# A change to a kernel

A Trainium2 kernel in raw Bass. Each change is traced through the code before it is run; then its result is given, and at the end why.

## The inputs

From the reference program:

~~~python
D_MODEL = 1024
BATCH = 1
SEQ = 512
DEPTH = 1
D_MIX = D_MODEL
HEAD_DIM = 64
D_ATTN = D_MIX // 2
N_HEADS = D_ATTN // HEAD_DIM
D_CONV = D_MIX - D_ATTN
D_IN = 3 * D_ATTN + 2 * D_CONV
CONV_WIDTH = 31
DILATED_BRANCHES = ((128, 1), (512, 4), (2048, 16))
ATTN_BLOCK = 128
N_GROUPS = 4
EXPERTS_PER_GROUP = 8
N_EXPERTS = N_GROUPS * EXPERTS_PER_GROUP
TOP_K_INNER = 2
D_EXPERT = D_MODEL // 2
MOE_BLOCK = 256
NORM_EPS = 1e-6
N_MOD = 6
CHUNK = 64
Q_BLOCK = 128
N_META = 16
SB_HEADS = 8
SB_HEAD_DIM = 64
GLA_HEADS = 4
GLA_HEAD_DK = 128
GLA_HEAD_DV = 256
GATE_RANK = 16
GATE_TAU = 16.0
D_FF = 2816
CONV_W = 3
N_BRANCHES = 2
EPS = 1e-6
SB_WIDTH = SB_HEADS * SB_HEAD_DIM
GLA_K_WIDTH = GLA_HEADS * GLA_HEAD_DK
GLA_V_WIDTH = GLA_HEADS * GLA_HEAD_DV
IN_WIDTHS = (SB_WIDTH, SB_WIDTH, SB_WIDTH, GLA_K_WIDTH, GLA_K_WIDTH, GLA_V_WIDTH, GLA_V_WIDTH, GATE_RANK, N_BRANCHES * D_MODEL)
_drawn_inputs = setup_inputs
def setup_inputs(seed=0):
    out = dict(first_inputs(seed))
    for name, value in second_inputs(seed + 1).items():
        if name != "x":
            out[name + "_2"] = value
    return out
def setup_inputs(seed=0):
    import zlib
    import numpy as np
    out = dict(_drawn_inputs(seed))
    spreads = {}
    factors = {'b_mod': 2.709,
     'g_norm1': 5.246,
     'conv_b': 8.0,
     'conv_ln_g': 7.401,
     'conv_ln_b': 7.242,
     'g_norm2': 3.135,
     'b_router_group': 8.0,
     'b_router_expert': 7.546,
     'gla_head_norm_2': 4.907,
     'norm_mix_post_2': 3.483,
     'norm_ffn_pre_2': 3.2,
     'conv_b_2': 5.098,
     'norm_ffn_post_2': 4.93}
    for name, (base, spread) in spreads.items():
        noise = np.random.default_rng([zlib.crc32(name.encode()), seed]).standard_normal(out[name].shape)
        drawn = base * np.exp(spread * noise) if base else spread * noise
        out[name] = __import__('jax').numpy.asarray(drawn.astype(out[name].dtype))
    for name, factor in factors.items():
        out[name] = (out[name] * factor).astype(out[name].dtype)
    return out
~~~

## The kernel

This version passes the check below. Parts that the changes do not touch are left out, as marked.

~~~python
import math
from contextlib import ExitStack
import concourse.bass as bass
from concourse import mybir
ALU = mybir.AluOpType
ACT = mybir.ActivationFunctionType
F32 = mybir.dt.float32
I32 = mybir.dt.int32
F32R = mybir.dt.float32r
U32 = mybir.dt.uint32
AX_X = mybir.AxisListType.X
P = 128
D = 1024
KT = D // P
SEQ = 512
TT = SEQ // P
META = 16
L2 = SEQ + META
HALF = L2 // 2
# ... lines 20 to 23 left out
HEADS, HD = 8, 64
# ... lines 25 to 31 left out
GH, DK, DV = 4, 128, 256
# ... lines 33 to 44 left out
def columns_chunk(w, c0, width=512):
# ... lines 46 to 49 left out
def build_program(nc, a, out):
    ctx = ExitStack()
    with ctx:
        fixed = 24070
        fixed_mem = ctx.enter_context(nc.sbuf_tensor("fixed", [P, fixed], F32))
        psum = ctx.enter_context(nc.psum_tensor("psum", [P, 8, 512], F32))
# ... lines 56 to 67 left out
        before = region(P)
        upto = region(P)
        future = region(P)
# ... lines 71 to 98 left out
        with nc.sbuf_tensor("first_block_memory", [P, 14576], F32) as arena:
# ... lines 100 to 119 left out
        with nc.sbuf_tensor("linear_memory", [P, 14410], F32) as arena:
# ... lines 121 to 126 left out
        g["xP"] = ctx.enter_context(nc.sbuf_tensor("mix_parts", [P, 2, KT, L2], F32R))[:, :, :, :]
        g["arena"] = ctx.enter_context(nc.sbuf_tensor("mix_memory", [P, 5960], F32))
# ... lines 129 to 132 left out
def col(g, name):
    at = 0
# ... lines 135 to 139 left out
MOD_SLOTS, COLUMN_SLOTS = 2, 4
def first_weights(g):
    w = g["a"]["w_in"][0]
    chunks, pieces = [], []
# ... lines 144 to 159 left out
class Mods:
    def __init__(self, g, arrived, column_arrived):
        at = RAW_SLOTS * RAW
# ... lines 163 to 172 left out
    def load(self, sp, c):
# ... lines 174 to 176 left out
        dst, src = columns_chunk(self.w, 512 * c)(self.slots[c % MOD_SLOTS])
# ... lines 178 to 185 left out
    step(dve.scalar_tensor_tensor(out=acc, in0=w[:, k, :], scalar=g["csil"][:, k:k + 1], in1=acc,
                                  op0=ALU.mult, op1=ALU.add))
# ... lines 188 to 200 left out
def input_projection(g):
    nc, a, psum, arena = g["nc"], g["a"], g["psum"], g["arena"]
# ... lines 203 to 235 left out
    with ExitStack() as cx:
# ... lines 237 to 245 left out
        ready, taken = sem("projection_in_psum"), sem("projection_taken")
        zeroed, dve_step, gated = sem("pads_zeroed"), sem("p1_dve_step"), sem("gated")
# ... lines 248 to 332 left out
        def _(act):
            def normed_row(k):
# ... lines 335 to 338 left out
                act.activation(hTP[:, 0, k, :], psum[:, 4 + k % 4, :], ACT.Identity, bias=modc[:, k:k + 1],
                               scale=A[:, k:k + 1]).then_inc(h_high, 1)
            def take(n):
                act.wait_ge(ready, n + 1)
                src, m = psum[:, n % 4 if n < 16 else 4 + n % 4, :], n % 4
                if n < 4:
                    act.activation(uT[:, m, TAPS - 1:TAPS - 1 + SEQ], src, ACT.Copy).then_inc(taken, 1)
                elif n < 8:
                    act.activation(y[:, m, :], src, ACT.Sigmoid).then_inc(taken, 1)
                elif n < 12:
                    act.activation(qT[:, m, :], src, ACT.Copy, scale=HD ** -0.5).then_inc(taken, 1)
                elif n < 16:
                    act.activation(kT[:, m, :], src, ACT.Copy).then_inc(taken, 1)
                else:
                    act.activation(v[:, m, :], src, ACT.Copy).then_inc(taken, 1)
            def spread_taps(s):
                steps = len(range(s, TAPS, SHIFTS))
                for c in range(P // GROUP):
                    act.activation(w4[GROUP * s:GROUP * s + GROUP, :, 0:steps, c],
                                   taps[GROUP * c:GROUP * c + GROUP, :, s::SHIFTS], ACT.Copy).then_inc(spread, 1)
            r = 0
            act.dma_start(c_rows[0:KT, :], a["c"].rearrange("a (k p) -> (a k) p", p=P)).then_inc(c_in, 16)
            for name, k in COLS:
                src = a[name].rearrange("a (k p) -> (a k) p", p=P)
                act.dma_start(rows1[r:r + k, :], src).then_inc(params, 16)
# ... lines 364 to 379 left out
            act.activation(g["cols1"], psum[:, COLS_BANK, 0:N_COLS], ACT.Copy).then_inc(cols_sb, 1)
            act.activation(bias_cols, psum[:, COLS_BANK, N_COLS:N1], ACT.Copy).then_inc(cols_sb, 1)
            act.activation(g["convw"], psum[:, COLS_BANK, N1:N1 + N2], ACT.Copy).then_inc(cols_sb, 1)
            act.activation(g["convw2"], psum[:, COLS_BANK, N1 + N2:N1 + N2 + N3], ACT.Copy).then_inc(cols_sb, 1)
# ... lines 384 to 386 left out
            act.activation(mod_rows, psum[:, MOD_BANK, :], ACT.Copy).then_inc(rows_sb, 1)
# ... lines 388 to 392 left out
            act.wait_ge(zeroed, 4)
# ... lines 394 to 399 left out
        def _(dve):
# ... lines 401 to 458 left out
            dve.wait_ge(zeroed, 2)
# ... lines 460 to 496 left out
        last = pe.transpose(g["psum"][:, 4 + k % 4, t * P:(t + 1) * P], g["xn"][:, t, k * P:(k + 1) * P], g["ident"])
    return last
def idle_products(g, pe, bank, count):
    for _ in range(count):
# ... lines 501 to 510 left out
def attention_and_conv(g):
    nc, a, psum, arena = g["nc"], g["a"], g["psum"], g["arena"]
    late, modacc = g["late"], g["modacc"]
    qT, kT, v, uT, y = g["qT"], g["kT"], g["v"], g["uT"], g["y"]
# ... lines 515 to 529 left out
    S_BANK, T_BANK, O_BANK, L_BANK, C_BANK, M_BANK = 0, 2, 4, 5, 6, 7
# ... lines 531 to 533 left out
    with ExitStack() as cx:
# ... lines 535 to 545 left out
        def _(pe):
            def scores(s):
                pair, i = divmod(s, TT)
                if s:
                    pe.wait_ge(s_sb, 2 * s)
                n = (i + 1) * P
                for r in range(2):
                    row = slice(HD * r, HD * r + HD)
                    pe.matmul(psum[:, S_BANK + r, 0:n], qT[row, pair, i * P:n], kT[row, pair, 0:n],
                              start=True, stop=True).then_inc(s_ps, 1)
# ... lines 556 to 629 left out
        def _(act):
# ... lines 631 to 636 left out
            def take_probs(s):
# ... lines 638 to 640 left out
                for r in range(2):
                    act.wait_ge(pt_ps, 2 * s + r + 1)
                    act.activation(PT[pair % 2][:, r, 0:i + 1, i * P:(i + 1) * P],
                                   psum[:, T_BANK + r, 0:(i + 1) * P].rearrange("p (j n) -> p j n", j=i + 1), ACT.Copy).then_inc(pt_sb, 1)
# ... lines 645 to 647 left out
            def mod_rows(i):
                row, half = divmod(i, 2)
                out, src = modacc[:, 2048 + 512 * i:2560 + 512 * i], psum[:, S_BANK + half, :]
                if row in (1, 2):
                    act.wait_ge(rows_ps, 2 * row + 2)
                    out = modacc[:, 2048 + D * row:2048 + D * row + D].rearrange("p (k n) -> p n k", k=KT)[:, 64 * half:64 * half + 64, :]
                    src = src.rearrange("p (n k) -> p n k", k=KT)
                else:
                    act.wait_ge(rows_ps, i + 1)
                act.activation(out, src, ACT.Copy).then_inc(rows_sb, 1)
# ... lines 658 to 678 left out
        def _(dve):
# ... lines 680 to 689 left out
            def scores(s):
                pair, i = divmod(s, TT)
                n = (i + 1) * P
                off = SEQ - n
                if s >= 3:
                    dve.wait_ge(pt_ps, 2 * s - 4)
                for r in range(2):
                    u = 2 * s + r
                    dve.wait_ge(s_ps, u + 1)
                    dve.tensor_tensor(sc[:, s % 3, r, 0:n], bias[:, (2 * pair + r) % 4, off:], psum[:, S_BANK + r, 0:n],
                                      ALU.add).then_inc(s_sb, 1)
                for r in range(2):
                    u = 2 * s + r
                    dve.wait_ge(s_sb, u + 1)
                    dve.tensor_reduce(nmax[:, u:u + 1], sc[:, s % 3, r, 0:n], AX_X, ALU.max, negate=True).then_inc(mx, 1)
# ... lines 705 to 732 left out
        def _(sp):
            zero_rows = zero_stores(g, sp)
            shift_tile(g, sp, 1)
            for n in range(2):
                dst, src = columns_chunk(a["w_out"][0], 512 * n)(g["wout"][n])
                sp.dma_start(dst, src).then_inc(g["wout_in"][n], 16)
# ... lines 739 to 741 left out
def output_and_routing(g, sem, dma_sem):
    nc, a, psum, late, dram = g["nc"], g["a"], g["psum"], g["late"], g["dram"]
# ... lines 744 to 776 left out
    both, earlier, where = tiles(EXPERTS), tiles(EXPERTS), tiles(EXPERTS)
# ... lines 778 to 785 left out
    ready, taken = sem("mix_in_psum"), sem("mix_taken")
# ... lines 787 to 797 left out
    def route_sync(sp):
# ... lines 799 to 805 left out
        for i, (sem, count) in enumerate(((ready, 2 * TT - 1), (ready, 2 * TT), (h2s, 2 * TT), (h2_low, TT), (r_ps, TT)), 2):
# ... lines 807 to 875 left out
    def route_act(act):
        act.wait_ge(vr, 1)
        act.activation(deviation, variance, ACT.Sqrt).then_inc(rt, 1)
        for m in range(CM):
            act.wait_ge(z_ok, m + 1)
            act.activation(y[:, m, :], y[:, m, :], ACT.Silu, bias=col(g, "conv_ln_b")[:, m:m + 1],
                           scale=col(g, "conv_ln_g")[:, m:m + 1]).then_inc(conv_out, 1)
        act.wait_ge(eps_ok, 1)
        for t in range(TT):
# ... lines 885 to 887 left out
            act.activation(rstd[:, t:t + 1], ss[:, t:t + 1], ACT.Sqrt, bias=eps_col, scale=1.0 / D).then_inc(root, 1)
            for half in range(2):
                act.wait_ge(t_ps, 2 * t + half + 1)
                act.activation(h2T[:, 4 * half:4 * half + 4, t * P:(t + 1) * P],
                               psum[:, 4 + half, :].rearrange("p (k n) -> p k n", k=4), ACT.Copy).then_inc(t_sb, 1)
            act.activation(h2P[:, 0, t, :], h2[:, t, :], ACT.Copy).then_inc(h2_high, 1)
# ... lines 894 to 899 left out
    def route_dve(dve, choose_rows):
        step = Steps(dve, dstep)
# ... lines 902 to 923 left out
        def choose(t):
# ... lines 925 to 928 left out
            row = logits[:, t, :]
# ... lines 930 to 958 left out
        step(dve.scalar_tensor_tensor(out=sc2.rearrange("p (k n) -> p k n", k=KT), in0=sc2.rearrange("p (k n) -> p k n", k=KT),
                                      scalar=1.0, in1=strided(g2, KT), op0=ALU.add, op1=ALU.mult))
# ... lines 961 to 989 left out
        step(dve.scalar_tensor_tensor(out=over, in0=ranks, scalar=BR - 0.5, in1=shift.unsqueeze(1).to_broadcast([P, TT, EXPERTS]),
                                      op0=ALU.is_ge, op1=ALU.mult))
# ... lines 992 to 996 left out
        step(dve.scalar_tensor_tensor(out=by_choice(place), in0=chosen.rearrange("p t k -> p k t"), scalar=float(BR),
                                      in1=by_choice(dest_at), op0=ALU.mult, op1=ALU.add))
# ... lines 999 to 1038 left out
def experts(g):
    nc, psum, dram, late, arena = g["nc"], g["psum"], g["dram"], g["late"], g["arena"]
# ... lines 1041 to 1050 left out
    BX, BG, BU, BH, BY = 0, 2, 3, 4, 5
    half = lambda h: slice(BR * h, BR * h + BR)
# ... lines 1053 to 1065 left out
    with ExitStack() as cx:
# ... lines 1067 to 1123 left out
        def _(pe):
            def select(s, u, part):
                bank = BX + u % 2
# ... lines 1127 to 1201 left out
        def _(act):
            def take_x(s, i, u):
                act.wait_ge(x_ps, s + 1)
                act.activation(xT[:, i, 2 * u:2 * u + 2, :], psum[:, BX + u % 2, :].rearrange("p (k n) -> p k n", k=2),
                               ACT.Copy).then_inc(xt_ok, 1)
# ... lines 1207 to 1289 left out
RAW_SLOTS, RAW = 3, 2048
PIECE2 = 1024
W_SLOTS = 4
class Parts:
    def __init__(self, g, chunks, pieces, arrived, high_ok, low_ok):
        self.ring = g["ring"].rearrange("p s n -> p (s n)")
        self.chunks, self.pieces, self.arrived = chunks, pieces, arrived
        self.high_ok, self.low_ok = high_ok, low_ok
        self.issued, self.done, self.weights, self.spare = 0, {}, None, None
        self.last = [max(p for p, piece in enumerate(pieces) if piece[0] == c) for c in range(len(chunks))]
    def raw(self, c):
        at = (c % RAW_SLOTS) * RAW
        return self.ring[:, at:at + RAW]
    def load_until(self, sp, n):
        while self.issued < n:
# ... lines 1305 to 1307 left out
            dst, src = self.chunks[c](self.raw(c))
            sp.dma_start(dst, src).then_inc(self.arrived[c % RAW_SLOTS], 16)
            self.issued += 1
    def slot(self, p, part):
        where = self.pieces[p][2]
        if where >= W_SLOTS:
            at = 2 * (where - W_SLOTS)
# ... lines 1315 to 1317 left out
        c, cut, _, _, shape = self.pieces[p]
# ... lines 1319 to 1329 left out
    def high(self, act, p):
        if p >= len(self.pieces):
            return
        c, _, _, before, _ = self.pieces[p]
        act.wait_ge(self.arrived[c % RAW_SLOTS], 16 * (c // RAW_SLOTS + 1))
        if before in self.done:
            sem, value = self.done[before]
            act.wait_ge(sem, value)
        raw, out = self.views(p, 0)
        act.activation(out, raw, ACT.Copy).then_inc(self.high_ok, 1)
# ... lines 1340 to 1344 left out
        _, out = self.views(p, 1)
# ... lines 1346 to 1348 left out
def columns(w, c0, width=256):
# ... lines 1350 to 1358 left out
def later_weights(g):
    a = g["a"]
    w_in, merge = a["w_in_2"][0], 4624
    chunks, pieces = [], []
    def add(chunk, *cuts):
        chunks.append(chunk)
        for cut, k, where, before in cuts:
            pieces.append((len(chunks) - 1, cut, where, before, k))
    def column_half(m):
        return lambda raw: raw.rearrange("p (k n) -> p k n", k=KT)[:, :, m * P:(m + 1) * P]
    def cut_of(k0, k, width):
        return lambda raw: raw[:, k0 * width:(k0 + k) * width].rearrange("p (k n) -> p k n", k=k)
    def ring(n):
        return n % W_SLOTS, n - W_SLOTS
    def two(chunk, cuts, k):
        n = len(pieces)
        add(chunk, *[(cut, k) + ring(n + i) for i, cut in enumerate(cuts)])
# ... lines 1376 to 1382 left out
    n = len(pieces)
# ... lines 1384 to 1399 left out
    assert len(pieces) == WO_AT
# ... lines 1401 to 1406 left out
    assert len(pieces) == UP_AT
    for j in range(FM // 2):
# ... lines 1409 to 1411 left out
        for i in range(2):
            for c in (up, gate):
                n = len(pieces)
                before = n - 4 if n >= UP_AT + 4 else WO_AT + 2 + n - UP_AT
                pieces.append((c, column_half(i), n % W_SLOTS, before, KT))
    assert len(pieces) == DOWN_AT
    for i in range(FM // 2):
        two(block_of_rows(a["w_ffn_down_2"][0], 2 * P * i, 2, 0, D), [cut_of(0, 1, D), cut_of(1, 1, D)], 1)
    return chunks, pieces
Q_AT, K_AT, V_AT, GQ_AT, LR_AT, GK_AT, GV_AT, GR_AT = 0, 4, 8, 12, 16, 17, 21, 29
MGLA_AT, MSB_AT, GOUT_AT, SBO_AT, WO_AT, UP_AT = 37, 45, 53, 61, 65, 73
# ... lines 1423 to 1427 left out
def turned(pe, out, w, x, lo, width, k_tiles=KT, m0=0):
    for k in range(k_tiles):
        last = three(pe, out, lambda part: w(part)[:, k, m0:m0 + P], lambda part: x(part)[:, k, lo:lo + width],
                     k == 0, k == k_tiles - 1)
    return last
def token_columns(t):
    return slice(META + t * P, META + (t + 1) * P) if t < TT else slice(0, P)
def combine(g, sem, dma_sem):
    a, psum, rows_memory, dram = g["a"], g["psum"], g["rows_memory"], g["dram"]
# ... lines 1437 to 1468 left out
    def finish_dve(dve):
        step = Steps(dve, dstep)
# ... lines 1471 to 1482 left out
        def pre_norm(t):
            i, n = t + 1, P if t >= 0 else META
            src = res[:, t, :] if t >= 0 else meta
# ... lines 1486 to 1489 left out
            dve.scalar_tensor_tensor(out=hn[0:n, i % 2, :], in0=src[0:n, :], scalar=rstd2[0:n, i:i + 1], in1=gpre[0:n, :],
                                     op0=ALU.mult, op1=ALU.mult).then_inc(hn_ok, 1)
        def low_rows(i):
            for half in range(2):
                dve.wait_ge(hn_high, 2 * i + half + 1)
                out, src = place(1, i, half)
                high, _ = place(0, i, half)
                dve.tensor_tensor(out, src, high.bitcast(F32), ALU.subtract).then_inc(hn_low, 1)
        for p in range(Q_AT, K_AT):
# ... lines 1499 to 1510 left out
    def finish_act(act):
        def squares_of(src, out, n, done, count):
            if squared[0]:
                act.wait_ge(*squared[0])
            act.activation(squares[0:n, :], src, ACT.Square, accum_out=out).then_inc(done, 1)
            squared[0] = (done, count)
        squared = [None]
        def first_half(t):
# ... lines 1519 to 1521 left out
            act.activation(rstd[:, t:t + 1], ss[:, t:t + 1], ACT.Sqrt, bias=eps_col, scale=1.0 / D).then_inc(root, 1)
        def second_half(t):
# ... lines 1524 to 1528 left out
            act.activation(rstd2[0:n, i:i + 1], ss2[0:n, i:i + 1], ACT.Sqrt, bias=eps_col[0:n, :], scale=1.0 / D).then_inc(root2, 1)
        def take(i):
            for half in range(2):
                act.wait_ge(hn_ps, 2 * i + half + 1)
                out, src = place(0, i, half)
                act.activation(out, src, ACT.Copy).then_inc(hn_high, 1)
        def weigh(t):
            act.wait_ge(y_in[t], 32)
            y0 = y[:, 2 * t, :]
            act.activation(y0, y0, ACT.Copy, scale=weight[:, 2 * t:2 * t + 1]).then_inc(weighted, 1)
        for p in range(Q_AT, K_AT):
# ... lines 1540 to 1553 left out
    def finish_pe(pe):
        def project(m):
            w = parts.use(pe, Q_AT + m)
            turned(pe, psum[:, 4 + m, 0:HALF], w, lambda part: hnP[:, part], 0, HALF)
# ... lines 1558 to 1566 left out
                last.then_inc(hn_ps, 1)
            if i >= 3:
                pe.wait_ge(hn_low, 6)
                project(2 * (i - 3))
                project(2 * (i - 3) + 1)
    return finish_sync, finish_pool, finish_pe, finish_act, finish_dve
HISTORY = 2
UP_PARTS = ((META - HISTORY, 256 + HISTORY), (META + 256, 256))
# ... lines 1575 to 1598 stand in the diff
        ready, taken, zeroed = sem("sb_projection_in_psum"), sem("sb_projection_taken"), sem("sb_pads_set")
        z_ps, z_sb, soft, sp_ok, dstep = sem("z_in_psum"), sem("z_ready"), sem("log_term_ready"), sem("softplus_ready"), sem("sb_dve_step")
        astep = sem("sb_act_step")
        q_ps, q_sb = sem("linear_queries_in_psum"), sem("linear_queries_taken")
        r_ps, arg_ok, w_ok, pv_ps, pv_sb = sem("rest_in_psum"), sem("exponent_ready"), sem("stick_weights_ready"), sem("sb_out_in_psum"), sem("sb_out_ready")
        block = cx.enter_context(nc.Block())
# ... lines 1605 to 1613 stand in the diff
        def _(pe):
            for n in range(EARLY):
                pe.nop().then_inc(ready, 1)
            def project(n):
# ... lines 1618 to 1624 stand in the diff
                c, t = row_outputs[r]
                n = len(outputs) + r
                pe.wait_ge(taken, n - 3)
                cols = token_columns(t)
                for j in range(2):
                    w = parts.use(pe, V_AT + 2 * c + j)
                    for k in range(4):
                        last = three(pe, psum[:, BANKS[n % 4], 0:256], lambda part: hnP[:, part, 4 * j + k, cols],
                                     lambda part: w(part)[:, k, :], j + k == 0, j == 1 and k == 3)
                last.then_inc(ready, 1)
                if t == TT:
                    parts.read_by(V_AT + 2 * c, ready, n + 1)
                    parts.read_by(V_AT + 2 * c + 1, ready, n + 1)
            for n in range(EARLY, len(outputs)):
                project(n)
            def linear_query(h):
                w = parts.use(pe, GQ_AT + h // 2)
                if h:
                    pe.wait_ge(q_sb, h)
# ... lines 1644 to 1664 stand in the diff
                for n, i in enumerate((3, 2, 1, 0, "x", "m")):
                    before = {0: 6 * h - 1, 1: 6 * h - 2, 2: 6 * h + 1, 3: 6 * h + 2, 4: 6 * h + 3, 5: 6 * h}[n]
# ... lines 1667 to 1672 stand in the diff
                        last = pe.matmul(psum[0:META, 3, :], ones[:, 0:META], tail[:, Z_AT[0]:Z_AT[0] + 512], start=False, stop=True)
                    else:
                        w = (TT - i) * P
                        o = psum[:, 3 + n % 2, 0:w]
                        last = pe.matmul(o, upto, s[:, Z_AT[i]:Z_AT[i] + w], start=True, stop=(i == 3))
                        if i < 3:
                            later_keys = s if i == 2 else tail
                            last = pe.matmul(o[:, P:], ones, later_keys[:, Z_AT[i + 1]:Z_AT[i + 1] + w - P], start=False, stop=True)
                    last.then_inc(r_ps, 1)
            def values(h):
# ... lines 1683 to 1721 stand in the diff
            def take_rows(r):
                c, t = row_outputs[r]
# ... lines 1724 to 1730 stand in the diff
                take_projection(n)
            step = Steps(act, astep)
            def log_term(h):
                act.wait_ge(z_sb, 6 * h + 6)
                if h >= 2:
                    act.wait_ge(pv_ps, 2 * (h - 1))
                z, w = zbuf[:, h % 2, :], wbuf[:, h % 2, :]
                step(act.activation(w, z, ACT.Abs))
                step(act.activation(w, w, ACT.Exp, scale=-1.0))
                act.activation(w, w, ACT.Ln, bias=1.0).then_inc(soft, 1)
            def take(h):
                lo = 64 * (h % 2)
                act.wait_ge(pv_ps, 2 * h + 1)
# ... lines 1744 to 1750 stand in the diff
            log_term(1)
            for r in range(2, TT + 1):
                take_rows(r)
            parts.high(act, GQ_AT)
            take_rows(TT + 1)
            parts.high(act, GQ_AT + 1)
            for r in range(TT + 2, 2 * (TT + 1)):
                take_rows(r)
            parts.high(act, GQ_AT + 2)
            parts.high(act, GQ_AT + 3)
            for h in range(HEADS):
# ... lines 1762 to 1764 left out
                act.activation(gq[:, h // 2, (h % 2) * HALF:(h % 2 + 1) * HALF], psum[:, 7, 0:HALF], ACT.Copy,
                               scale=DK ** -0.5).then_inc(q_sb, 1)
                take(h)
                if h % 2:
                    parts.high(act, GQ_AT + h // 2 + W_SLOTS)
                if h + 2 < HEADS:
                    log_term(h + 2)
        @block.vector
        def _(dve):
# ... lines 1774 to 1795 stand in the diff
                step(dve.scalar_tensor_tensor(out=s, in0=z, scalar=0.0, in1=w, op0=ALU.max, op1=ALU.add))
                for i in (2, 1, 0):
                    o, later_keys = Z_AT[i], (s if i == 2 else w)
                    step(dve.tensor_copy(w[:, o:o + P], s[:, o:o + P]))
                    step(dve.tensor_tensor(w[:, o + P:o + (TT - i) * P], s[:, o + P:o + (TT - i) * P],
                                           later_keys[:, Z_AT[i + 1]:Z_AT[i + 1] + (TT - i - 1) * P], ALU.add))
                dve.engine_nop().then_inc(sp_ok, 1)
            def exponents(h):
                z = zbuf[:, h % 2, :]
                for n, i in enumerate((3, 2, 1, 0, "x", "m")):
                    dve.wait_ge(r_ps, 6 * h + n + 1)
                    if i == "m":
                        p, r = z[0:META, Z_META:Z_META + META], psum[0:META, 2, META:2 * META]
                    elif i == "x":
                        p, r = z[0:META, Z_META + META:], psum[0:META, 3, :]
                    else:
# ... lines 1812 to 1820 stand in the diff
            for h in range(HEADS):
                exponents(h)
                if h < 2:
                    parts.low(dve, GQ_AT + 2 + h)
                elif h % 2 == 0:
                    parts.low(dve, GQ_AT + h // 2 - 1 + W_SLOTS)
# ... lines 1827 to 1833 stand in the diff
            parts.load_until(sp, 13)
    parts.new_phase()
def gated_linear(g):
    nc, a, psum, arena, big, small = g["nc"], g["a"], g["psum"], g["arena"], g["big"], g["small"]
    parts, hnP, ones, ident = g["parts"], g["hnP"], g["ones"], g["ident"]
    GW = GH * L2
    flat = lambda x: x.rearrange("p h n -> p (h n)")
# ... lines 1841 to 1843 left out
    qe, ke = heads(big[:, 0:GW]), heads(big[:, GW:2 * GW])
    g["oT"] = oT = big[:, 0:2 * GW].rearrange("p (k n) -> p k n", k=KT)
    g["gr"] = gr = big[:, 3 * GW:3 * GW + (TT + 1) * HALF].rearrange("p (i n) -> p i n", i=TT + 1)
# ... lines 1847 to 1857 left out
    wup, lrT = late[0:16, 0:512], late[0:16, 512:512 + L2]
# ... lines 1859 to 1870 left out
    BANKS = [0, 1, 2]
# ... lines 1872 to 1883 left out
    with ExitStack() as cx:
        sem, dma_sem = g["semaphores"](cx)
        ready, taken, small_in = sem("gla_projection_in_psum"), sem("gla_projection_taken"), dma_sem("gate_weights_loaded")
# ... lines 1887 to 1906 left out
        def _(pe):
            def bank(n):
                if n >= len(BANKS):
                    pe.wait_ge(taken, n - len(BANKS) + 1)
                return psum[:, BANKS[n % len(BANKS)], :]
            w = parts.use(pe, LR_AT)
            for i in range(2):
                turned(pe, bank(LR + i)[:, 0:HALF], w, x, i * HALF, HALF).then_inc(ready, 1)
# ... lines 1915 to 1917 left out
            for h in range(GH):
                for i in range(2):
                    pe.matmul(bank(LR + 2 + 2 * h + i)[:, 0:HALF], wup[:, h * P:(h + 1) * P], lrT[:, i * HALF:(i + 1) * HALF],
                              start=True, stop=True).then_inc(ready, 1)
            for h in range(GH):
                w = parts.use(pe, GK_AT + h)
                for i in range(2):
                    turned(pe, bank(GK + 2 * h + i)[:, 0:HALF], w, x, i * HALF, HALF).then_inc(ready, 1)
# ... lines 1926 to 1941 left out
            def value_rows(r):
                c, t = row_outputs[r]
                out = bank(ROWS + r)[:, 0:256]
# ... lines 1945 to 1964 left out
            for c, (c0, n) in enumerate(span):
# ... lines 1966 to 1990 left out
                lo, width = UP_PARTS[c % 2]
                turned(pe, psum[:, 7, 0:width], w, x, lo, width).then_inc(gr_ps, 1)
# ... lines 1993 to 2003 left out
        def _(act):
            step = Steps(act, astep)
            def take(n, dst, rows_, width, scale=1.0, func=ACT.Copy, bias=None):
                act.wait_ge(ready, n + 1)
                kw = {} if bias is None else {"bias": bias}
                act.activation(dst, psum[0:rows_, BANKS[n % 3], 0:width], func, scale=scale, **kw).then_inc(taken, 1)
            half = lambda x, h, i: x[:, h, i * HALF:(i + 1) * HALF]
            for i in range(2):
                take(LR + i, lrT[:, i * HALF:(i + 1) * HALF], 16, HALF)
            parts.high(act, LR_AT + W_SLOTS)
            act.wait_ge(nb_ok, 1)
            for h in range(GH):
                for i in range(2):
                    take(LR + 2 + 2 * h + i, half(qe, h, i), P, HALF, scale=-1.0, func=ACT.Identity, bias=nbias[:, h:h + 1])
# ... lines 2018 to 2020 left out
            step(act.activation(flat(e), flat(e), ACT.Exp, scale=-1.0))
            act.activation(flat(e), flat(e), ACT.Ln, bias=1.0).then_inc(soft, 1)
            for h in range(GH):
                for i in range(2):
                    take(GK + 2 * h + i, half(k, h, i), P, HALF)
# ... lines 2026 to 2033 left out
            for n in range(LEVELS):
                act.wait_ge(diff, n + 1)
                act.activation(level_part(e, n), level_part(e, n), ACT.Exp, scale=1.0 / 16).then_inc(e_ok, 1)
# ... lines 2037 to 2039 left out
            act.activation(flat(e), flat(cs), ACT.Exp, scale=-1.0 / 16).then_inc(qd_e, 1)
# ... lines 2041 to 2047 left out
            def take_oT(c):
                c0, n = span[c]
                for i in range(2):
                    act.wait_ge(oT_ps, 2 * c + i + 1)
                    act.activation(oT[:, 4 * i:4 * i + 4, c0:c0 + n],
                                   psum[:, 5 + i, :].rearrange("p (k n) -> p k n", k=4)[:, :, 0:n], ACT.Copy).then_inc(oT_ok, 1)
            for c, (c0, n) in enumerate(span):
                act.wait_ge(kd_ps, c + 1)
                act.activation(kd[0:n, c % 2, :], psum[0:n, 0, :], ACT.Copy).then_inc(kd_sb, 1)
# ... lines 2057 to 2065 left out
                width = UP_PARTS[c % 2][1]
                act.activation(gr[:, c, 0:width], psum[:, 7, 0:width], ACT.Copy).then_inc(gr_sb, 1)
# ... lines 2068 to 2079 left out
                step(dve.scalar_tensor_tensor(out=masks[:, l, :], in0=xor, scalar=1.0, in1=g["before"], op0=ALU.is_equal,
                                              op1=ALU.mult))
# ... lines 2082 to 2178 left out
        _, n = self.rows(t)
        for i, bank in enumerate(banks):
# ... lines 2181 to 2194 left out
        for i, bank in enumerate(banks):
            c = slice(512 * i, 512 * i + 512)
            step(dve.scalar_tensor_tensor(out=tmp[0:n, c], in0=self.g["psum"][0:n, bank, :], scalar=rstd, in1=gain[0:n, c],
                                          op0=ALU.mult, op1=ALU.mult))
        dve.tensor_tensor(rows, rows, tmp[0:n, 0:D], ALU.add).then_inc(self.added, 1)
FFN_BANKS = (2, 0, 3, 1, 4, 5)
WO_ORDER = [(j, n) for n in range(2) for j in range(4)]
WO_FIRST = [(0, 0), (1, 0), (2, 0), (0, 1), (3, 0), (1, 1), (2, 1), (3, 1)]
def mix_and_project(g):
    nc, a, psum, arena, big, small = g["nc"], g["a"], g["psum"], g["arena"], g["big"], g["small"]
    parts, hnP, xP, ident, sbT, oT = g["parts"], g["hnP"], g["xP"], g["ident"], g["sbT"], g["oT"]
# ... lines 2206 to 2215 left out
    BANKS = [0, 1, 2, 3]
# ... lines 2217 to 2219 left out
    half = lambda x, n: x[:, n // 2, UP_PARTS[n % 2][0]:sum(UP_PARTS[n % 2])]
    bank = lambda n: psum[:, BANKS[n % 4], 0:UP_PARTS[n % 2][1]]
    gate_of = lambda n: tmp[:, n % 2, 0:UP_PARTS[n % 2][1]]
    with ExitStack() as cx:
        sem, dma_sem = g["semaphores"](cx)
        loads = dma_sem("mix_gain_loaded")
        ready, gate_ok, taken = sem("mixing_in_psum"), sem("gate_ready"), sem("mixing_taken")
# ... lines 2227 to 2243 left out
        def _(pe):
            def output(n, first, group, x, k_tiles=KT, tiles=1):
# ... lines 2246 to 2248 left out
                before = n - len(BANKS)
                if before >= GOUT:
                    pe.wait_ge(taken, before - GOUT + 1)
                elif before >= EARLY:
                    pe.wait_ge(gate_ok, before + 1)
                turned(pe, bank(n), w, x, *UP_PARTS[i], k_tiles, (m % tiles) * P).then_inc(ready, 1)
# ... lines 2255 to 2299 left out
            lo, width = UP_PARTS[0]
# ... lines 2301 to 2304 left out
        def _(act):
            def gate(n, dst, func):
                if n >= EARLY:
                    act.wait_ge(ready, produced(n))
                act.activation(dst, g["gr"][:, n, 0:UP_PARTS[n % 2][1]] if n < EARLY else bank(n), func).then_inc(gate_ok, 1)
            def high_output(n):
                act.wait_ge(gated, n + 1)
                act.activation(half(xP[:, 0], n), half(oT, n), ACT.Copy).then_inc(o_high, 1)
# ... lines 2313 to 2330 left out
            for k in range(4):
                act.activation(sbP[:, 0, k, :], sbT[:, k, :], ACT.Copy).then_inc(sb_high, 1)
# ... lines 2333 to 2336 left out
            for n in range(16):
                act.wait_ge(mixed, n + 1)
                act.activation(half(xP[:, 0], n), half(sg_gla, n), ACT.Copy).then_inc(m_high, 1)
# ... lines 2340 to 2353 left out
            def take(t):
                for h in range(2):
                    act.wait_ge(hn_ps, 2 * t + h + 1)
                    out, src = place(0, t, h)
                    act.activation(out, src, ACT.Copy).then_inc(hn_high, 1)
# ... lines 2359 to 2374 left out
        def _(dve):
# ... lines 2376 to 2390 left out
            for k in range(4):
                dve.wait_ge(sb_high, k + 1)
                dve.tensor_tensor(sbP[:, 1, k, :], sbT[:, k, :], sbP[:, 0, k, :].bitcast(F32), ALU.subtract).then_inc(sb_low, 1)
            for n in range(16):
                dve.wait_ge(gate_ok, GLA + n + 1)
                dve.wait_ge(ready, produced(GOUT + n))
                dve.tensor_tensor(half(sg_gla, n), half(sg_gla, n), bank(GOUT + n), ALU.mult).then_inc(taken, 1)
# ... lines 2398 to 2404 left out
            for n in range(16):
                dve.wait_ge(gate_ok, SBG + n + 1)
                dve.wait_ge(ready, produced(SBO + n))
                dve.tensor_tensor(half(sg_sb, n), half(sg_sb, n), bank(SBO + n), ALU.mult).then_inc(taken, 1)
# ... lines 2409 to 2429 left out
            def low_rows(t):
                for h in range(2):
                    dve.wait_ge(hn_high, 2 * t + h + 1)
                    out, src = place(1, t, h)
                    high, _ = place(0, t, h)
                    dve.tensor_tensor(out, src, high.bitcast(F32), ALU.subtract).then_inc(hn_low, 1)
# ... lines 2436 to 2454 left out
def feed_forward(g):
    nc, a, psum, arena, big, small = g["nc"], g["a"], g["psum"], g["arena"], g["big"], g["small"]
# ... lines 2457 to 2467 left out
    BANKS = FFN_BANKS
    convw = lambda j, m: g["convw2"][:, j * FM + m:j * FM + m + 1]
    with ExitStack() as cx:
        sem, dma_sem = g["semaphores"](cx)
        loads, stored = dma_sem("ffn_gain_loaded"), dma_sem("output_stored")
        ready, taken, dstep = sem("ffn_in_psum"), sem("ffn_taken"), sem("ffn_dve_step")
# ... lines 2474 to 2479 left out
        def _(pe):
            def bank(n):
# ... lines 2482 to 2487 left out
            for m in range(FM):
                w = parts.use(pe, UP_AT + 2 * m)
                for i, (lo, width) in enumerate(UP_PARTS):
# ... lines 2491 to 2493 left out
                    else:
                        turned(pe, bank(n)[:, 0:width], w, tokens, lo, width).then_inc(ready, 1)
# ... lines 2496 to 2498 left out
                turned(pe, bank(3 * m + 2)[:, c], w, tokens, META + c.start, SEQ - c.start).then_inc(ready, 1)
# ... lines 2500 to 2519 left out
        def high_product(act, m):
            if m < FM:
# ... lines 2522 to 2524 left out
                act.activation(prodP[:, m % AHEAD, 0, :], products[m], ACT.Copy).then_inc(prod_high, 1)
# ... lines 2526 to 2531 left out
        def _(act):
            for m in range(FM):
                if m >= 2:
                    act.wait_ge(conv_ok, m - 1)
                at = 0
                for i, (_, width) in enumerate(UP_PARTS):
                    act.wait_ge(ready, 3 * m + i + 1)
                    act.activation(up[:, m % 2, at:at + width], psum[:, BANKS[(3 * m + i) % 6], 0:width], ACT.Copy).then_inc(taken, 1)
# ... lines 2540 to 2558 left out
        def _(dve):
            step = Steps(dve, dstep)
            def conv(m):
                dve.wait_ge(taken, 2 * m + 2)
                src, dst = up[:, m % 2, :], y[:, m % 2, :]
# ... lines 2564 to 2569 left out
            def product(m):
                dve.wait_ge(act_ok, m + 1)
                dve.wait_ge(ready, 3 * m + 3)
                dve.tensor_tensor(products[m], y[:, m % 2, :], psum[:, BANKS[(3 * m + 2) % 6], :], ALU.mult).then_inc(prod_ok, 1)
# ... lines 2574 to 2620 left out
~~~

## The check

Each version is built for the chip and then run in the instruction-level simulator with its race detector on. The run must end, and the outputs must be finite and agree with the reference within bounds. A version can fail by a data race, a semaphore race, a deadlock, NaN or inf, wrong values, a read of memory that it has not written, or a refusal by the build. The simulator fills memory that was never written with NaN and refuses most reads of bytes that still belong to an earlier tile.

## Change 1, to the kernel above

~~~diff
--- before.py
+++ after.py
@@ -1575,24 +1575,29 @@
 Z_AT = {3: 0, 2: 128, 1: 384, 0: 768}
 Z_META = 1280
 Z_ALL = Z_META + L2
+K_ROWS, LATER_KEYS, S3_AT = META + 2 * P, META + 2 * P, 32
 def stick_breaking(g):
     nc, a, psum, arena, big = g["nc"], g["a"], g["psum"], g["arena"], g["big"]
     parts, hnP, ones, upto, future = g["parts"], g["hnP"], g["ones"], g["upto"], g["future"]
     sbuf = big[:, 0:2 * Z_ALL].rearrange("p (i n) -> p i n", i=2)
     g["sbT"] = sbT = big[:, 8 * L2:12 * L2].rearrange("p (m n) -> p m n", m=4)
-    qT = sbT
     g["gq"] = gq = big[:, 7656:7656 + 4 * L2].rearrange("p (h n) -> p h n", h=GH)
-    kz = arena[:, 0:8 * L2].rearrange("p (h n) -> p h n", h=HEADS)
+    q2 = arena[:, 0:8 * L2].rearrange("p (h n) -> p h n", h=HEADS)
     o = 8 * L2
     v = arena[:, o:o + 2560].rearrange("p (t n) -> p t n", t=TT + 1)
     o += 2560
     wbuf = arena[:, o:o + 2 * Z_ALL].rearrange("p (i n) -> p i n", i=2)
     o += 2 * Z_ALL
     zbuf = arena[:, o:o + 2 * Z_ALL].rearrange("p (i n) -> p i n", i=2)
+    o += 2 * Z_ALL
+    k2 = [src[:, at:at + K_ROWS] for src, at in [(big, 6336 + K_ROWS * n) for n in range(4)] +
+          [(big, 2 * Z_ALL), (big, 2 * Z_ALL + K_ROWS), (big, 9768), (arena, o)]]
     x = lambda part: hnP[:, part]
     BANKS = [4, 5, 6, 7]
     EARLY = 4
     outputs = [(Q_AT, m, i) for i in range(2) for m in range(4)] + [(K_AT, m, i) for m in range(4) for i in range(2)]
+    columns_of = lambda first, i: ((0, HALF), (HALF, HALF))[i] if first == Q_AT else ((0, LATER_KEYS), (LATER_KEYS, 2 * P))[i]
+    PIECES = (("0", 0, 0), ("x", 1, 1), ("1", 0, 0), ("2", 1, 1), ("3", 1, 2), ("m", 1, 2))
     row_outputs = [(c, t) for c in range(2) for t in range(TT + 1)]
     with ExitStack() as cx:
         sem, dma_sem = g["semaphores"](cx)
@@ -1605,9 +1610,6 @@
         @block.gpsimd
         def _(pool):
             step = Steps(pool, zeroed)
-            for h in range(HEADS):
-                lo = 64 * (1 - h % 2)
-                step(pool.memset(kz[lo:lo + 64, h, :], 0.0))
             step(pool.memset(v[:, TT, :], 0.0))
             step(pool.memset(zbuf[:, :, Z_META:], NEG))
         @block.tensor
@@ -1618,7 +1620,8 @@
                 first, m, i = outputs[n]
                 w = parts.use(pe, first + m)
                 pe.wait_ge(taken, n - 3)
-                turned(pe, psum[:, BANKS[n % 4], 0:HALF], w, x, i * HALF, HALF).then_inc(ready, 1)
+                lo, width = columns_of(first, i)
+                turned(pe, psum[:, BANKS[n % 4], 0:width], w, x, lo, width).then_inc(ready, 1)
                 if i == 1:
                     parts.read_by(first + m, ready, n + 1)
             def project_rows(r):
@@ -1644,21 +1647,22 @@
                 turned(pe, psum[:, 7, 0:HALF], w, x, (h % 2) * HALF, HALF).then_inc(q_ps, 1)
                 if h % 2:
                     parts.read_by(GQ_AT + h // 2, q_ps, h + 1)
-            def scores(h):
-                q = qT[:, h // 2, :]
-                for n, i in enumerate((3, 2, 1, 0, "x", "m")):
-                    c = 6 * h + n
-                    if c >= 2:
-                        before = {0: 6 * h - 1, 1: 6 * h - 2, 2: c - 1, 3: c - 1, 4: c - 1, 5: 6 * h}[n]
-                        if before > 0:
-                            pe.wait_ge(z_sb, before)
+            def scores(h, pieces):
+                for n in pieces:
+                    i, r, bank = PIECES[n]
+                    row = slice(HD * r, HD * r + HD)
+                    before = {0: 6 * h - 2, 2: 6 * h + 2, 4: 6 * h}.get(n, 0)
+                    if before > 0:
+                        pe.wait_ge(z_sb, before)
                     if i == "m":
-                        pe.matmul(psum[0:META, 2, 0:META], kz[:, h, 0:META], q[:, 0:META], start=True, stop=True).then_inc(z_ps, 1)
+                        out, k, q = psum[0:META, bank, 0:META], k2[h][row, 0:META], q2[row, h, 0:META]
                     elif i == "x":
-                        pe.matmul(psum[0:META, 0, :], kz[:, h, 0:META], q[:, META:], start=True, stop=True).then_inc(z_ps, 1)
+                        out, k, q = psum[0:META, bank, :], k2[h][row, 0:META], q2[row, h, META:]
                     else:
-                        lo = META + i * P
-                        pe.matmul(psum[:, n % 2, 0:L2 - lo], kz[:, h, lo:lo + P], q[:, lo:], start=True, stop=True).then_inc(z_ps, 1)
+                        t = int(i)
+                        lo, at = META + t * P, (0, P, META, META + P)[t]
+                        out, k, q = psum[:, bank, S3_AT if t == 3 else 0:][:, 0:L2 - lo], k2[h][row, at:at + P], q2[row, h, lo:]
+                    pe.matmul(out, k, q, start=True, stop=True).then_inc(z_ps, 1)
             def rest(h):
                 s, tail = sbuf[:, h % 2, :], wbuf[:, h % 2, :]
                 pe.wait_ge(sp_ok, h + 1)
@@ -1667,6 +1671,7 @@
                     if before > 0:
                         pe.wait_ge(arg_ok, before)
                     if i == "m":
+                        pe.wait_ge(z_sb, 6 * min(h + 2, HEADS))
                         last = pe.matmul(psum[0:META, 2, META:2 * META], upto[:, 0:META], s[:, Z_META:Z_META + META], start=True, stop=True)
                     elif i == "x":
                         pe.matmul(psum[0:META, 3, :], upto[:, 0:META], s[:, Z_META + META:], start=True, stop=False)
@@ -1683,39 +1688,48 @@
                 w = wbuf[:, h % 2, :]
                 pe.wait_ge(w_ok, h + 1)
                 if h:
-                    pe.wait_ge(pv_sb, 2 * h)
+                    pe.wait_ge(pv_sb, 3 * h)
                 hc = slice(h * HD, (h + 1) * HD)
-                pe.matmul(psum[0:HD, 5, :], v[:, TT, hc], w[:, Z_META + META:], start=True, stop=False)
-                for i in range(TT):
-                    last = pe.matmul(psum[0:HD, 5, i * P:], v[:, i, hc], w[:, Z_AT[i]:Z_AT[i] + (TT - i) * P],
-                                     start=False, stop=(i == TT - 1))
+                first, second = psum[0:HD, 5, :], psum[HD:2 * HD, 5, :]
+                for out, i in ((first, "x"), (second, 1), (first, 0), (second, 2), (second, 3)):
+                    if i == "x":
+                        pe.matmul(out, v[:, TT, hc], w[:, Z_META + META:], start=True, stop=False)
+                    else:
+                        last = pe.matmul(out[:, i * P:], v[:, i, hc], w[:, Z_AT[i]:Z_AT[i] + (TT - i) * P], start=(i == 1), stop=(i in (0, 3)))
                 last.then_inc(pv_ps, 1)
                 pe.matmul(psum[0:HD, 6, 0:META], v[:, TT, hc], w[:, Z_META:Z_META + META], start=True, stop=True).then_inc(pv_ps, 1)
-            pe.wait_ge(zeroed, HEADS + 1)
+            pe.wait_ge(zeroed, 1)
             pe.wait_ge(taken, 16)
-            scores(0)
-            scores(1)
+            scores(0, range(6))
+            scores(1, range(6))
             for r in range(len(row_outputs)):
                 project_rows(r)
             pe.wait_ge(taken, len(outputs) + len(row_outputs))
             for h in range(HEADS):
                 rest(h)
                 linear_query(h)
+                if h + 2 < HEADS:
+                    scores(h + 2, (0, 1))
                 values(h)
                 if h + 2 < HEADS:
-                    scores(h + 2)
+                    scores(h + 2, (2, 3, 4, 5))
         @block.scalar
         def _(act):
             def take_projection(n):
                 first, m, half = outputs[n]
                 act.wait_ge(ready, n + 1)
-                src = psum[:, BANKS[n % 4], 0:HALF]
-                i = slice(half * HALF, (half + 1) * HALF)
-                if first == Q_AT:
-                    last = act.activation(qT[:, m, i], src, ACT.Copy, scale=HD ** -0.5)
-                else:
-                    act.activation(kz[0:64, 2 * m, i], src[0:64, :], ACT.Copy)
-                    last = act.activation(kz[64:128, 2 * m + 1, i], src[64:128, :], ACT.Copy)
+                bank = psum[:, BANKS[n % 4], :]
+                lo, width = columns_of(first, half)
+                for r in range(2):
+                    src, h = bank[HD * r:HD * r + HD, :], 2 * m + r
+                    if first == Q_AT:
+                        for d in range(2):
+                            last = act.activation(q2[HD * d:HD * d + HD, h, lo:lo + width], src[:, 0:width], ACT.Copy, scale=HD ** -0.5)
+                    elif half == 0:
+                        act.activation(k2[h][HD:, 0:META], src[:, 0:META], ACT.Copy)
+                        last = act.activation(k2[h][0:HD, 0:2 * P], src[:, META:LATER_KEYS], ACT.Copy)
+                    else:
+                        last = act.activation(k2[h][HD:, META:], src[:, 0:2 * P], ACT.Copy)
                 last.then_inc(taken, 1)
                 if half == 1:
                     parts.high(act, first + m + W_SLOTS)
@@ -1724,7 +1738,7 @@
                 n = len(outputs) + r
                 act.wait_ge(ready, n + 1)
                 if t == TT:
-                    act.wait_ge(zeroed, HEADS + 1)
+                    act.wait_ge(zeroed, 1)
                 rows = P if t < TT else META
                 act.activation(v[0:rows, t, c * 256:(c + 1) * 256], psum[0:rows, BANKS[n % 4], 0:256], ACT.Copy).then_inc(taken, 1)
             for n in range(len(outputs)):
@@ -1744,7 +1758,7 @@
                 act.activation(sbT[lo:lo + 64, h // 2, META:], psum[0:HD, 5, :], ACT.Copy).then_inc(pv_sb, 1)
                 act.wait_ge(pv_ps, 2 * h + 2)
                 act.activation(sbT[lo:lo + 64, h // 2, 0:META], psum[0:HD, 6, 0:META], ACT.Copy).then_inc(pv_sb, 1)
-            act.wait_ge(zeroed, HEADS + 2)
+            act.wait_ge(zeroed, 2)
             log_term(0)
             take_rows(0)
             take_rows(1)
@@ -1774,22 +1788,30 @@
             step = Steps(dve, dstep)
             for p in range(K_AT, GQ_AT):
                 parts.low(dve, p)
-            def take_scores(h):
+            def take_scores(h, pieces):
                 z = zbuf[:, h % 2, :]
                 if h >= 2:
                     dve.wait_ge(w_ok, h - 1)
-                for n, i in enumerate((3, 2, 1, 0, "x", "m")):
+                for n in pieces:
+                    i, _, bank = PIECES[n]
                     dve.wait_ge(z_ps, 6 * h + n + 1)
                     if i == "m":
-                        last = dve.tensor_tensor(z[0:META, Z_META:Z_META + META], psum[0:META, 2, 0:META], future[0:META, 0:META], ALU.add)
+                        last = dve.tensor_tensor(z[0:META, Z_META:Z_META + META], psum[0:META, bank, 0:META], future[0:META, 0:META], ALU.add)
                     elif i == "x":
-                        last = dve.tensor_copy(z[0:META, Z_META + META:], psum[0:META, 0, :])
+                        last = dve.tensor_copy(z[0:META, Z_META + META:], psum[0:META, bank, :])
                     else:
-                        w, o = (TT - i) * P, Z_AT[i]
-                        if i < 3:
-                            dve.tensor_copy(z[:, o + P:o + w], psum[:, n % 2, P:w])
-                        last = dve.tensor_tensor(z[:, o:o + P], psum[:, n % 2, 0:P], future, ALU.add)
+                        t = int(i)
+                        w, o, src = (TT - t) * P, Z_AT[t], psum[:, bank, S3_AT if t == 3 else 0:]
+                        if t < 3:
+                            dve.tensor_copy(z[:, o + P:o + w], src[:, P:w])
+                        last = dve.tensor_tensor(z[:, o:o + P], src[:, 0:P], future, ALU.add)
                     last.then_inc(z_sb, 1)
+            def add_later_keys(h):
+                lo = 64 * (h % 2)
+                dve.wait_ge(pv_ps, 2 * h + 1)
+                dve.wait_ge(pv_sb, 3 * h + 1)
+                out = sbT[lo:lo + 64, h // 2, META + P:]
+                dve.tensor_tensor(out, out, psum[HD:2 * HD, 5, P:], ALU.add).then_inc(pv_sb, 1)
             def softplus(h):
                 z, w, s = zbuf[:, h % 2, :], wbuf[:, h % 2, :], sbuf[:, h % 2, :]
                 dve.wait_ge(soft, h + 1)
@@ -1812,9 +1834,9 @@
                         w = (TT - i) * P
                         p, r = z[:, Z_AT[i]:Z_AT[i] + w], psum[:, 3 + n % 2, 0:w]
                     dve.tensor_tensor(p, p, r, ALU.subtract).then_inc(arg_ok, 1)
-            dve.wait_ge(zeroed, HEADS + 2)
-            take_scores(0)
-            take_scores(1)
+            dve.wait_ge(zeroed, 2)
+            take_scores(0, range(6))
+            take_scores(1, range(6))
             softplus(0)
             parts.low(dve, GQ_AT)
             parts.low(dve, GQ_AT + 1)
@@ -1827,7 +1849,10 @@
                 if h + 1 < HEADS:
                     softplus(h + 1)
                 if h + 2 < HEADS:
-                    take_scores(h + 2)
+                    take_scores(h + 2, (0, 1))
+                add_later_keys(h)
+                if h + 2 < HEADS:
+                    take_scores(h + 2, (2, 3, 4, 5))
             parts.low(dve, GK_AT + 2)
         @block.sync
         def _(sp):
~~~

### Trace

1. The diff by hunk.
- Layout: `kz` and `qT = sbT` go. `q2` takes arena 0:4224, and eight `k2` tiles of 272 columns are added. `columns_of` and `PIECES` are new.
- Pool: the eight `kz` memsets go, so `zeroed` ends at 2.
- PE projection: K outputs are 272 and 256 columns wide.
- PE `scores`: 64-row matmuls, banks 0, 1, 2, and new waits on `z_sb`.
- PE `rest`: one more wait on `z_sb` before "m".
- PE `values`: bank 5 is split into partitions 0:64 and 64:128, and `pv_sb` counts by 3.
- ACT: projection copies go into `q2` and `k2`; `zeroed` thresholds change.
- DVE: `take_scores` takes pieces, and `add_later_keys` is new.

2. Space. The arena offset runs 4224, 6784, 10400, 14016, and the last `k2` ends at 14288, below `linear_memory`'s 14410. In `big`, `sbuf` ends at 3616, two `k2` tiles end at 4160, and `sbT` spans 4224:6336. Four tiles span 6336:7424 and `gq` spans 7656:9768. The last tile there spans 9768:10040. These are disjoint. The extent and other tenants of `big` are in left-out lines.

3. Are the key tiles filled where they are read? K half 0 puts meta keys at `k2[h][HD:, 0:META]` and tokens 0:256 at `[0:HD, 0:2 * P]`. Half 1 writes 256 columns at `[HD:, META:]`. Reads: t=0 at 0 and t=1 at 128 use r=0; t=2 at 16 and t=3 at 144 use r=1; x and m use columns 0:16 with r=1. All match. `q2` is copied to both partition halves, so operand rows agree. `pe.wait_ge(taken, 16)` covers all 16 outputs, since each output's last copy increments after its earlier ones on a strict FIFO engine.

4. Is losing the zeros a fault? Contraction is now over 64 rows of one head, so no cross-head product exists. `v` is increment 1 and `zbuf` increment 2, which matches the new thresholds.

5. `values`. At h=0, "x" with start clears quadrants 0-1 of bank 5, and i=1 with start clears quadrants 2-3. Pieces 0, 2 and 3 accumulate at columns 0:, 256: and 384:. Second-half columns 0:128 are unwritten, and the add reads only `P:`. The last matmul is i=3; the Trainium skill's TensorE page says matmuls complete in program order, so `pv_ps` covers both halves. The two halves are column tiles, which may share a bank.

6. `pv_sb`. Each head gives two ACT increments and one DVE increment. `values(h)` waits 3h, thus 0, 3, ..., 21. Before `pv_ps` reaches 2h+1 the count is exactly 3h, and the DVE add itself waits 3h+1, so only ACT's first copy can supply that value. The add's read of `sbT` is ordered. Its one SBUF input and one PSUM input do not form a pair of SBUF inputs in different quadrants.

7. Deadlock? For h=0, PE runs rest(0), the query, scores(2, (0,1)), values(0), and the remaining scores(2). DVE runs exponents(0), softplus(1), pieces 0-1, the add, and pieces 2-5. Piece 2 on PE waits `z_sb` 14, supplied by DVE pieces 0-1 before the add. rest(1) waits 18, supplied after the add, which needs only values(0) and take(0). For h=7 the wait is 48, the final total. No cycle appears.

8. Banks 0 and 1. Piece 0 waits 6h-2, so the previous head's "1" and "2" are read. Piece 1 writes bank 1 while DVE reads bank 0. Piece 2 waits 6h+2, and piece 3 uses bank 1 while bank 0 is read. Bank 0 sees only row tile 0 and bank 1 only row tile 64, so the tiles never share a bank.

9. Bank 2 between heads. Piece 4 waits 6h, so the earlier head's "3" and "m" are consumed. `rest` writes columns 16:32 after `z_sb` reaches 6(h+2). For scores(h+2), piece 4 follows `w_ok`, whose producing line is left out; its data need exponents(h). Data columns 0:16, 16:32 and 32:160 are disjoint.

10. Bank 2 inside one head. `PIECES` gives `("3", 1, 2), ("m", 1, 2)`. The dictionary `{0: 6 * h - 2, 2: 6 * h + 2, 4: 6 * h}.get(n, 0)` gives 0 for n=5, so PE has no wait between "3" and "m". For h=0, "3" increments `z_ps` to 5, and DVE needs only `dve.wait_ge(z_ps, 6 * h + n + 1)`, which is 5. It then reads `psum[:, 2, 32:160]` on all four quadrants. PE may be writing `psum[0:META, 2, 0:META]`, in quadrant 0 of that bank, and its increment to 6 is not awaited. Does another line order them? The next PE wait on `z_sb` comes after "m", and DVE's wait for 6 comes after its read. Nothing orders the pair, for h=0, a middle head (h=4: 29 against 30) or h=7 (47 against 48).

11. Does disjointness of columns excuse it? The Trainium skill's PSUM page says TensorE writing against VectorE reading one bank and quadrant raises a collision even at disjoint columns, with wrong data for the reader. The old form kept "m" in bank 2 and the token pieces and "x" in banks 0 and 1, so the pair is new. The overlap window is short, because "m" has 16 columns directly behind "3". Detection therefore depends on ordering being tracked by bank rather than by overlapping bytes.

12. Weighing. Layout, values, counts and progress close. The remaining fault is the unordered PE write of "m" beside the DVE read of "3" in bank 2, absent a wait on every head. The forecast is a PSUM bank conflict reported as a race; if only overlapping bytes are checked, the version would pass.

Verdict before the run: it fails with a data race (chance of passing: 46 in 100).

### Result

The version failed with a data race.

~~~text
PsumBankConflict: PSUM bank conflict (core 0): DVE READ(psum) and the earlier PE WRITE(psum) both use PSUM bank 2, partitions 0-31, and nothing orders them: the earlier instruction is PE instruction #3609 and engine DVE is only synchronized with PE instructions through #3608.
Prior Instruction I-7357 :  PE Matmult out=[dt.float32@psum_set+1024:[[4096, 16], [1, 16]]] in=[dt.float32@linear_memory_set+922240:[[14410, 64], [1, 16]], dt.float32@fixed_set+1552960:[[24070, 64], [1, 16]]] start_tensor_calc=True stop_tensor_calc=True tile_size=(64, 32) tile_position=(64, 0)  update:S[z_in_psum]++1
Current Instruction I-8397 : DVE TensorTensor wait:S[z_in_psum]>=5 out=[dt.float32@linear_memory_set+10400:[[14410, 128], [1, 128]]] in=[dt.float32@psum_set+1056:[[4096, 128], [1, 128]], dt.float32@fixed_set+16896:[[24070, 128], [1, 128]]] op=AluOpType.add  update:S[z_ready]++1
~~~

## Trying a fix

Step 10 found it. PE #3609 is the head 0 "m" matmul into `psum[0:META, 2, 0:META]`; the DVE add of "3" reads 1056, bank 2 column 32, after `z_in_psum` 5 only. DVE must wait for count 6, without stalling PE.

~~~diff
--- before.py
+++ after.py
@@ -1795,5 +1795,5 @@
                 for n in pieces:
                     i, _, bank = PIECES[n]
-                    dve.wait_ge(z_ps, 6 * h + n + 1)
+                    dve.wait_ge(z_ps, 6 * h + (n + 1 if n < 4 else 6))
                     if i == "m":
                         last = dve.tensor_tensor(z[0:META, Z_META:Z_META + META], psum[0:META, bank, 0:META], future[0:META, 0:META], ALU.add)
~~~

For every head, piece 4 on DVE now waits for both bank 2 matmuls. PE issues them together after `z_sb` reaches 6h and needs no later DVE count between them, so no cycle forms. The next head's piece 4 already waits for both reads. The remaining risk is a second fault this one hid: the shared `pv_sb` count, the split bank 5, or tenants of `big` in left-out lines. The printed counts close, so a pass is likelier. Chance of passing: 79 in 100.

The patched version passed the check.

The pass confirms that DVE's count of 6 before "3" orders the bank 2 pair; the patched version was not run on a chip. The patch cures the fault and gives up the overlap of the "3" add with the "m" matmul. The wait for count 6 is the choice that leaves PE unstalled: PE could instead wait before "m" for `z_sb` 6h+5, untested. The check reported no second fault.

## Why change 1 failed

The Trainium skill's PSUM page states the rule by bank and 32-partition quadrant, so disjoint columns do not excuse the pair.

Before the change, "m" alone used bank 2 among the score products, and `5: 6 * h` guarded it between heads. The change put "3" there and left n=5 without an entry.

On a chip. The harm comes whenever the two accesses overlap: the page gives a hardware error and wrong data for the reader (not run).

The trace in hindsight. The forecast was right. Step 10 decided it, with the counts 5 and 6 of head 0; step 11 supplied the rule. The first result settles step 12's doubt whether only overlapping bytes are checked: they are not.

Two small slips changed nothing. Step 6 says "waits 3h, thus 0, 3, ..., 21", but `if h:` skips the wait at head 0, so the waits are 3 to 21. Step 9 says "after `z_sb` reaches 6(h+2)"; the code has `6 * min(h + 2, HEADS)`, so head 7 waits 48, not 54, as step 7 had it.

Steps 2 and 9 rested partly on left-out lines: the extent of `big`, and the instruction that raises `w_ok`. The patched version passed with both as they were.

To carry over. When a change packs two matmul outputs into disjoint columns of one PSUM bank, check that each write is ordered against the other output's reader on another engine, judging by bank and 32-partition quadrant rather than by bytes. Either the writer waits for the read, or the reader waits until both writes are done. If one output moves to another bank, check that bank's existing users too.
